# A change to a kernel

A Trainium2 kernel in Tile for eight cores. Each change is traced through the code before it is run; then its result is given, and at the end why.

## The inputs

From the reference program:

~~~python
D_MODEL = 1024
BATCH = 1
SEQ = 1024
DEPTH = 1
LRU_WIDTH = D_MODEL
LRU_HEADS = 16
LRU_BLOCK = LRU_WIDTH // LRU_HEADS
CONV_WIDTH = 4
CONV_LEFT = 2
RGLRU_C = 8.0
N_DIR = 2
N_HEADS = 16
N_KV_HEADS = 4
HEAD_DIM = 64
GROUP = N_HEADS // N_KV_HEADS
WINDOW = 128
BLOCK = 128
D_FF = ((8 * D_MODEL // 3 + 255) // 256) * 256
N_BRANCH = 2
Q_W = N_HEADS * HEAD_DIM
KV_W = N_KV_HEADS * HEAD_DIM
IN_W = 2 * LRU_WIDTH + Q_W + 2 * KV_W + N_BRANCH * D_MODEL
EPS = 1e-6
NEG_INF = -1e30
kernel_name = "hybrid_rglru_swa_gated_encoder"
_drawn_inputs = setup_float32
def setup_float32(seed: int = 0) -> dict:
    key = jax.random.key(0)
    ks = jax.random.split(key, 20)
    f32 = jnp.float32
    x = jax.random.normal(ks[0], (BATCH, SEQ, D_MODEL), f32)
    norm_mix_g = 1.0 + 0.05 * jax.random.normal(ks[1], (DEPTH, D_MODEL), f32)
    w_in = jax.random.normal(ks[2], (DEPTH, D_MODEL, IN_W), f32) * D_MODEL ** -0.5
    b_gate = 0.01 * jax.random.normal(ks[3], (DEPTH, N_BRANCH * D_MODEL), f32)
    conv_w = jax.random.normal(ks[4], (DEPTH, CONV_WIDTH, LRU_WIDTH), f32) * CONV_WIDTH ** -0.5
    conv_b = 0.01 * jax.random.normal(ks[5], (DEPTH, LRU_WIDTH), f32)
    u = jax.random.uniform(ks[6], (DEPTH, N_DIR, LRU_WIDTH), f32, minval=0.9, maxval=0.999)
    p = u ** (1.0 / RGLRU_C)
    lru_lambda = jnp.log(p) - jnp.log1p(-p)
    lru_wa = jax.random.normal(ks[7], (DEPTH, N_DIR, LRU_HEADS, LRU_BLOCK, LRU_BLOCK), f32) * LRU_BLOCK ** -0.5
    lru_ba = 0.01 * jax.random.normal(ks[8], (DEPTH, N_DIR, LRU_WIDTH), f32)
    lru_wx = jax.random.normal(ks[9], (DEPTH, N_DIR, LRU_HEADS, LRU_BLOCK, LRU_BLOCK), f32) * LRU_BLOCK ** -0.5
    lru_bx = 0.01 * jax.random.normal(ks[10], (DEPTH, N_DIR, LRU_WIDTH), f32)
    attn_sink = 0.5 * jax.random.normal(ks[11], (DEPTH, N_HEADS), f32)
    w_out = jax.random.normal(ks[12], (DEPTH, D_MODEL, D_MODEL), f32) * D_MODEL ** -0.5
    norm_ffn_g = 1.0 + 0.05 * jax.random.normal(ks[13], (DEPTH, D_MODEL), f32)
    w_ffn_in = jax.random.normal(ks[14], (DEPTH, D_MODEL, 2 * D_FF), f32) * D_MODEL ** -0.5
    w_ffn_out = jax.random.normal(ks[15], (DEPTH, D_FF, D_MODEL), f32) * D_FF ** -0.5
    norm_final_g = 1.0 + 0.05 * jax.random.normal(ks[16], (D_MODEL,), f32)
    return {"x": x, "norm_mix_g": norm_mix_g, "w_in": w_in, "b_gate": b_gate,
            "conv_w": conv_w, "conv_b": conv_b, "lru_lambda": lru_lambda,
            "lru_wa": lru_wa, "lru_ba": lru_ba, "lru_wx": lru_wx, "lru_bx": lru_bx,
            "attn_sink": attn_sink, "w_out": w_out, "norm_ffn_g": norm_ffn_g,
            "w_ffn_in": w_ffn_in, "w_ffn_out": w_ffn_out, "norm_final_g": norm_final_g}
def setup_float32(seed=0):
    import zlib
    import numpy as np
    out = dict(_drawn_inputs(seed))
    spreads = {}
    factors = {'b_gate': 40.222, 'lru_ba': 64.0, 'lru_bx': 50.899, 'attn_sink': 5.651}
    for name, (base, spread) in spreads.items():
        noise = np.random.default_rng([zlib.crc32(name.encode()), seed]).standard_normal(out[name].shape)
        drawn = base * np.exp(spread * noise) if base else spread * noise
        out[name] = __import__('jax').numpy.asarray(drawn.astype(out[name].dtype))
    for name, factor in factors.items():
        out[name] = (out[name] * factor).astype(out[name].dtype)
    return out
def setup_inputs():
    return {k: jnp.asarray(v).astype(jnp.bfloat16) for k, v in setup_float32(0).items()}
~~~

## The kernel

This version passes the check below.

~~~python
import numpy as np
import ml_dtypes
import concourse.bass as bass
import concourse.tile as tile
from concourse import mybir, dve_ops
F32 = mybir.dt.float32
BF = mybir.dt.bfloat16
ACT = mybir.ActivationFunctionType
ALU = mybir.AluOpType
ALL8 = ("core_a", "core_b", "hbm")
D = 1024
S = 1024
FF = 2816
EPS = 1e-6
GROUPS = [list(range(8))]
def input_shard_spec():
    return {
        "conv_w": (None, None, ALL8),
        "conv_b": (None, ALL8),
        "lru_lambda": (None, None, ALL8),
        "lru_wa": (None, None, ALL8, None, None),
        "lru_wx": (None, None, ALL8, None, None),
        "lru_ba": (None, None, ALL8),
        "lru_bx": (None, None, ALL8),
        "attn_sink": (None, ALL8),
    }
def _bias_table():
    q = np.arange(128)
    k = np.arange(384)
    dist = np.abs(q[:, None] + 128 - k[None, :]).astype(np.float64)
    slopes = np.exp2(-8.0 * (np.arange(16) + 1.0) / 16)
    out = -slopes[:, None, None] * dist[None]
    out = np.where(dist[None] <= 128, out, -1e30)
    return out.astype(np.float32).reshape(8, 2, 128, 384).transpose(0, 2, 1, 3).copy()
def kernel(tc: tile.TileContext, ins: dict, outs: list) -> None:
    nc = tc.nc
    out = outs[0]
    x = ins["x"]
    w_in = ins["w_in"]
    pid = nc.partition_id()
    ident_d = nc.inline_tensor(np.eye(128).astype(ml_dtypes.bfloat16), name="ident_tab")
    bias_d = nc.inline_tensor(_bias_table().reshape(1024, 768), name="bias_tab")
    def vcopy(o, i):
        nc.vector.tensor_copy(o, i)
    with (
        tc.tile_pool(name="wts", bufs=1) as wts,
        tc.tile_pool(name="const", bufs=1) as cst,
        tc.tile_pool(name="mm", bufs=4, space=bass.MemoryType.PSUM) as pmm,
        tc.tile_pool(name="pst", bufs=2, space=bass.MemoryType.PSUM) as pst,
        tc.tile_pool(name="psv", bufs=2, space=bass.MemoryType.PSUM) as psv,
    ):
        wfi_v = ins["w_ffn_in"][0].rearrange("(k p) c -> p k c", p=128)
        chunks = [(0, 512), (512, 512), (1024, 512), (1536, 512), (2048, 512), (2560, 256)]
        wfi = {}
        def wfi_load(pool, c):
            c0, n = chunks[c]
            loads = []
            for gu in range(2):
                t = pool.tile([128, 8, n], BF, name=f"wfi{c}_{gu}")
                loads.append(nc.sync.dma_start(out=t[:], in_=wfi_v[:, :, gu * FF + c0:gu * FF + c0 + n]))
                wfi[c, gu] = t
            return loads
        wout = wts.tile([128, 8, D], BF, name="wout")
        ident = cst.tile([128, 128], BF, name="ident")
        eps_t = cst.tile([128, 1], F32, name="eps_t")
        vec = cst.tile([128, 32], F32, name="vec")
        xown = cst.tile([128, D], BF, name="xown")
        gfin = cst.tile([128, D], BF, name="gfin")
        mrg = cst.tile([128, 8, 128], BF, name="mrg")
        mall = cst.tile([128, 8, 128], BF, name="mall")
        with (
            tc.tile_pool(name="p1", bufs=1) as p1,
            tc.manual_schedule(engines={mybir.EngineType.PE, mybir.EngineType.Activation}),
        ):
            xT = p1.tile([128, 8, S], BF, name="xT")
            wt = {n: p1.tile([128, 8, 128], BF, name="w" + n) for n in ("u", "g", "q", "kv", "z0", "z1")}
            bias = p1.tile([128, 2, 384], F32, name="bias")
            win_v = w_in[0].rearrange("(k p) c -> p k c", p=128)
            def wload(n, off, w=128, lo=0):
                nc.sync.dma_start(out=wt[n][:, :, lo:lo + w], in_=win_v[:, :, bass.ds(off, w)])
            rows = p1.tile([32, 128], BF, name="rows")
            nc.vector.memset(rows[:], 0.0)
            nc.vector.memset(eps_t[:], EPS)
            g = nc.gpsimd
            sc = nc.scalar
            sc.dma_start(out=ident[:], in_=ident_d[:, :])
            nc.scalar.preload_act_table_set("natural_log_exp_and_others")
            sc.dma_start(out=rows[0:8, :], in_=ins["norm_mix_g"][0].rearrange("(k p) -> k p", p=128))
            sc.dma_start(out=rows[21:23, :], in_=ins["lru_lambda"][0])
            sc.dma_start(out=rows[16:20, :], in_=ins["conv_w"][0])
            sc.dma_start(out=rows[20:21, :], in_=ins["conv_b"][:, :])
            g.dma_start(out=rows[23:25, :], in_=ins["lru_ba"][0])
            g.dma_start(out=rows[25:27, :], in_=ins["lru_bx"][0])
            g.dma_start(out=rows[27:29, :], in_=ins["b_gate"][0].rearrange("(b c) -> b c", b=2)[:, bass.ds(pid * 128, 128)])
            sc.dma_start(out=rows[8:16, :], in_=ins["norm_ffn_g"][0].rearrange("(k p) -> k p", p=128))
            xts = []
            def xload(t):
                xt = p1.tile([128, D], BF, name="xt", tag="xt", bufs=8)
                nc.sync.dma_start(out=xt[:], in_=x[0, t * 128:(t + 1) * 128, :])
                xts.append(xt)
            for t in range(6):
                xload(t)
            wload("u", pid * 128)
            xload(6)
            xload(7)
            gw = {}
            for d in range(2):
                for nm in ("a", "x"):
                    t = p1.tile([128, 128], BF, name=f"gw{nm}{d}")
                    nc.gpsimd.memset(t[:], 0.0)
                    for h in range(2):
                        g.dma_start(out=t[64 * h:64 * h + 64, 64 * h:64 * h + 64], in_=ins["lru_w" + nm][0, d, h])
                    gw[nm, d] = t
            sink = p1.tile([128, 2], BF, name="sink")
            g.dma_start(out=sink[:], in_=ins["attn_sink"][0].unsqueeze(0).to_broadcast([128, 2]))
            g.dma_start(out=gfin[:], in_=ins["norm_final_g"][:].unsqueeze(0).to_broadcast([128, D]))
            wload("g", pid * 128 + 1024)
            wload("q", pid * 128 + 2048)
            wload("kv", (pid // 2) * 64 + 3072, 64, 0)
            wload("kv", (pid // 2) * 64 + 3328, 64, 64)
            nc.sync.dma_start(out=bias[:].rearrange("p h k -> p (h k)"), in_=bias_d[bass.ds(pid * 128, 128), :])
            wload("z0", pid * 128 + 3584)
            wload("z1", pid * 128 + 4608)
            nc.sync.dma_start(out=xown[:], in_=x[0, bass.ds(pid * 128, 128), :])
            nc.sync.dma_start(out=wout[:], in_=ins["w_out"][0].rearrange("(k p) c -> p k c", p=128))
            for c in range(4):
                wfi_load(wts, c)
            pv_ = pst.tile([128, 32], BF, name="pvec", tag="pt")
            nc.tensor.transpose(pv_[:], rows[:], ident[0:32, 0:32])
            nc.vector.tensor_copy(vec[:], pv_[:])
            gmix = lambda k: vec[:, k:k + 1]
            hb = p1.tile([128, 6], F32, name="hb")
            sp = p1.tile([128, 8], F32, name="sp")
            c4 = p1.tile([128, 4], F32, name="c4")
            nsink = p1.tile([128, 2], F32, name="nsink")
            cdiag = [p1.tile([128, 128], BF, name=f"cd{k}") for k in range(4)]
            ss = p1.tile([128, 8], F32, name="ss")
            rstd = p1.tile([128, 8], F32, name="rstd")
            u = p1.tile([128, S + 8], BF, name="u")
            nc.vector.memset(u[:, 0:2], 0.0)
            nc.vector.memset(u[:, S + 2:S + 8], 0.0)
            def mmtile():
                return pmm.tile([128, 512], F32, name="ps", tag="mm")
            def proj(n, half):
                ps = mmtile()
                for k in range(8):
                    nc.tensor.matmul(ps[:], wt[n][:, k, :], xT[:, k, half * 512:half * 512 + 512],
                                     start=(k == 0), stop=(k == 7))
                return ps
            def u_proj(h):
                ps = proj("u", h)
                nc.scalar.activation(u[:, 2 + 512 * h:514 + 512 * h], ps[:], ACT.Copy)
            def stats(pr):
                ta = 2 * pr
                sq = p1.tile([128, D], BF, name="sq", tag="sq", bufs=2)
                nc.scalar.activation(sq[:], xts[ta][:], ACT.Square, accum_out=ss[:, ta:ta + 1])
                sq = p1.tile([128, D], BF, name="sq", tag="sq", bufs=2)
                nc.vector.custom_op(dve_ops.TENSOR_TENSOR_REDUCE, out=sq[:], in0=xts[ta + 1][:], in1=xts[ta + 1][:],
                                    s0=0.0, s1=1.0, accum_out=ss[:, ta + 1:ta + 2])
                rs = rstd[:, ta:ta + 2]
                nc.scalar.activation(rs, ss[:, ta:ta + 2], ACT.Ln, scale=1.0 / D, bias=eps_t[:])
                nc.scalar.activation(rs, rs, ACT.Exp, scale=-0.5)
                for t in (ta, ta + 1):
                    xs = p1.tile([128, D], BF, name="xs", tag="xs", bufs=4)
                    nc.vector.tensor_scalar_mul(xs[:], xts[t][:], rstd[:, t:t + 1])
                    xss.append(xs)
            xss = []
            xbanks = {}
            def x_transposes(t):
                if t % 4 == 0:
                    xbanks[t // 4] = [pmm.tile([128, 2, 512], BF, name="xps", tag="mm") for i in range(4)]
                tt = t % 4
                for k in range(8):
                    nc.tensor.transpose(xbanks[t // 4][k // 2][:, k % 2, tt * 128:tt * 128 + 128],
                                        xss[t][:, k * 128:k * 128 + 128], ident[:])
            def x_evac(half):
                for k in range(8):
                    dst = xT[:, k, half * 512:half * 512 + 512]
                    src = xbanks[half][k // 2][:, k % 2, :]
                    if k % 2 == 1:
                        nc.scalar.activation(dst, src, ACT.Copy, scale=gmix(k))
                    else:
                        nc.vector.tensor_scalar_mul(dst, src, gmix(k))
            stats(0)
            x_transposes(0)
            x_transposes(1)
            stats(1)
            x_transposes(2)
            x_transposes(3)
            stats(2)
            x_evac(0)
            stats(3)
            u_proj(0)
            for t in range(4, 8):
                x_transposes(t)
            x_evac(1)
            nc.scalar.activation(sp[:, 0:2], vec[:, 21:23], ACT.Abs)
            nc.scalar.activation(sp[:, 0:2], sp[:, 0:2], ACT.Exp, scale=-1.0)
            nc.scalar.activation(sp[:, 0:2], sp[:, 0:2], ACT.Ln, bias=1.0)
            nc.gpsimd.tensor_scalar(sp[:, 2:4], vec[:, 21:23], -1.0, 0.0, ALU.mult, ALU.max)
            nc.gpsimd.tensor_tensor(sp[:, 4:6], sp[:, 0:2], sp[:, 2:4], ALU.add)
            nc.gpsimd.tensor_scalar_mul(c4[:, 0:2], sp[:, 4:6], 4.0)
            nc.gpsimd.tensor_scalar_mul(c4[:, 2:4], sp[:, 4:6], -4.0)
            nc.gpsimd.tensor_scalar_mul(hb[:], vec[:, 23:29], 0.5)
            nc.gpsimd.tensor_scalar_mul(nsink[:], sink[:], -1.0)
            for k in range(4):
                nc.gpsimd.tensor_scalar_mul(cdiag[k][:], ident[:], vec[:, 16 + k:17 + k])
            u_proj(1)
            nc.scalar.preload_act_table_set("gelu_apprx_tanh_and_others")
            G = p1.tile([128, S], BF, name="G", tag="xt", bufs=8)
            t0 = p1.tile([128, S], BF, name="t0", tag="xt", bufs=8)
            t1 = p1.tile([128, S], BF, name="t1", tag="xt", bufs=8)
            uc = p1.tile([128, S], BF, name="uc")
            hsl = [slice(0, 512), slice(512, 1024)]
            def g_proj(h):
                ps = proj("g", h)
                nc.scalar.activation(G[:, hsl[h]], ps[:], ACT.Gelu_apprx_tanh)
            def conv(h):
                ps = mmtile()
                for k in range(4):
                    nc.tensor.matmul(ps[:], cdiag[k][:], u[:, 512 * h + k:512 * h + k + 512], start=(k == 0), stop=(k == 3))
                nc.scalar.activation(uc[:, hsl[h]], ps[:], ACT.Identity, bias=vec[:, 20:21])
            tr = [p1.tile([128, S], F32, name=f"tr{d}", tag="tr", bufs=2) for d in range(2)]
            iu = [p1.tile([128, S], BF, name=f"iu{d}") for d in range(2)]
            ti = [p1.tile([128, S], BF, name=f"ti{d}") for d in range(2)]
            a = [p1.tile([128, S], F32, name=f"a{d}") for d in range(2)]
            th = [p1.tile([128, S], F32, name=f"th{d}") for d in range(2)]
            def gate(d, h):
                sl = hsl[h]
                ps = mmtile()
                nc.tensor.matmul(ps[:], gw["a", d][:], uc[:, sl], start=True, stop=True)
                nc.scalar.activation(tr[d][:, sl], ps[:], ACT.Tanh, scale=0.5, bias=hb[:, d:d + 1])
                ps = mmtile()
                nc.tensor.matmul(ps[:], gw["x", d][:], uc[:, sl], start=True, stop=True)
                nc.scalar.activation(ti[d][:, sl], ps[:], ACT.Tanh, scale=0.5, bias=hb[:, 2 + d:3 + d])
                nc.vector.tensor_scalar_add(ti[d][:, sl], ti[d][:, sl], 1.0)
                nc.gpsimd.tensor_tensor(iu[d][:, sl], ti[d][:, sl], uc[:, sl], ALU.mult)
            conv(0)
            conv(1)
            q = p1.tile([128, S], BF, name="q", tag="xt", bufs=8)
            kk = p1.tile([128, S], BF, name="kk", tag="xt", bufs=8)
            vT = p1.tile([128, S], BF, name="vT", tag="xt", bufs=8)
            vn = p1.tile([128, 8, 64], BF, name="vn")
            def q_proj(h):
                ps = proj("q", h)
                nc.vector.tensor_scalar_mul(q[:, hsl[h]], ps[:], 0.125)
            def kv_proj(h):
                ps = proj("kv", h)
                nc.vector.tensor_copy(kk[0:64, hsl[h]], ps[0:64, :])
                nc.scalar.activation(kk[64:128, hsl[h]], ps[0:64, :], ACT.Copy)
                nc.scalar.activation(vT[64:128, hsl[h]], ps[64:128, :], ACT.Copy, scale=0.5)
            gate(0, 0)
            gate(0, 1)
            nc.scalar.activation(th[0][:], tr[0][:], ACT.Tanh, scale=c4[:, 0:1], bias=c4[:, 0:1])
            q_proj(0)
            gate(1, 0)
            gate(1, 1)
            nc.scalar.activation(th[1][:], tr[1][:], ACT.Tanh, scale=c4[:, 1:2], bias=c4[:, 1:2])
            kv_proj(0)
            g_proj(0)
            g_proj(1)
            nc.scalar.preload_act_table_set("exp_and_others")
            for d in range(2):
                a2 = p1.tile([128, S], F32, name=f"a2{d}", tag="tr", bufs=2)
                nc.scalar.activation(a[d][:], tr[d][:], ACT.Exp, scale=c4[:, 2 + d:3 + d], bias=c4[:, 2 + d:3 + d])
                for h in range(2):
                    nc.gpsimd.tensor_tensor(a2[:, hsl[h]], a[d][:, hsl[h]], a[d][:, hsl[h]], ALU.mult)
                    nc.vector.scalar_tensor_tensor(th[d][:, hsl[h]], a2[:, hsl[h]], 1.0, th[d][:, hsl[h]], ALU.add, ALU.mult)
                if d == 0:
                    q_proj(1)
                    kv_proj(1)
            pvt = pst.tile([128, 8, 64], BF, name="pvt", tag="pt")
            for t in range(8):
                nc.tensor.transpose(pvt[:, t, :], vT[64:128, t * 128:t * 128 + 128], ident[64:128, 64:128])
            nc.vector.tensor_copy(vn[:], pvt[:])
            sneg = [p1.tile([128, 385], F32, name=f"sneg{i}") for i in range(4)]
            for i in range(4):
                nc.gpsimd.tensor_copy(sneg[i][:, 384:385], nsink[:, i % 2:i % 2 + 1])
            nm = p1.tile([128, 16], F32, name="nm")
            den = p1.tile([128, 16], F32, name="den")
            rden = p1.tile([128, 16], F32, name="rden")
            pns, ptss, pos = {}, {}, {}
            def blk(b):
                lo, hi = (1 if b == 0 else 0), (2 if b == 7 else 3)
                return lo, hi, (hi - lo) * 128
            def s_part(b):
                lo, hi, n = blk(b)
                for hd in range(2):
                    j = b * 2 + hd
                    pr = slice(64 * hd, 64 * hd + 64)
                    psS = mmtile()
                    nc.tensor.matmul(psS[:, 0:n], q[pr, b * 128:b * 128 + 128],
                                     kk[pr, (b + lo - 1) * 128:(b + hi - 1) * 128], start=True, stop=True)
                    sn = sneg[(b % 2) * 2 + hd]
                    nc.vector.custom_op(dve_ops.TENSOR_TENSOR_REDUCE_ADD_MIN, out=sn[:, 384 - n:384], in0=psS[:, 0:n],
                                        in1=bias[:, hd, lo * 128:hi * 128], s0=nsink[:, hd:hd + 1], s1=-1.0,
                                        accum_out=nm[:, j:j + 1])
                    p = p1.tile([128, 385], BF, name="p", tag="p", bufs=3)
                    nc.scalar.activation(p[:, 384 - n:385], sn[:, 384 - n:385], ACT.Exp, scale=-1.0, bias=nm[:, j:j + 1],
                                         accum_out=den[:, j:j + 1])
                    nc.vector.reciprocal(rden[:, j:j + 1], den[:, j:j + 1])
                    pn = p1.tile([128, 384], BF, name="pn", tag="pn", bufs=4)
                    nc.vector.tensor_scalar_mul(pn[:, 384 - n:384], p[:, 384 - n:384], rden[:, j:j + 1])
                    pns[j] = pn
            def t_part(b):
                lo, hi, n = blk(b)
                ptp = pst.tile([128, 2, 3, 128], BF, name="ptp", tag="pt")
                pts = p1.tile([128, 2, 3, 128], BF, name="pts", tag="pts", bufs=2)
                nb = hi - lo
                for hd in range(2):
                    for c in range(nb):
                        o = 384 - n + c * 128
                        nc.tensor.transpose(ptp[:, hd, c, :], pns[2 * b + hd][:, o:o + 128], ident[:])
                nc.vector.tensor_copy(pts[:, :, 0:nb, :], ptp[:, :, 0:nb, :])
                ptss[b] = pts
            groups = [(0, 4), (4, 2), (6, 2)]
            yA = p1.tile([128, S], F32, name="yA", tag="tr", bufs=2)
            yb = [p1.tile([128, 512], F32, name="yb", tag="yb", bufs=2) for i in range(2)]
            def v_part(b):
                lo, hi, n = blk(b)
                nb = hi - lo
                gi = [i for i, (s, n_) in enumerate(groups) if s <= b < s + n_][0]
                g0, gn = groups[gi]
                if b == g0:
                    pos[gi] = psv.tile([128, 4, 128], F32, name="po", tag="pv")
                po = pos[gi]
                for hd in range(2):
                    for c in range(nb):
                        nc.tensor.matmul(po[64 * hd:64 * hd + 64, b - g0, :], vn[:, b + lo - 1 + c, :], ptss[b][:, hd, c, :],
                                         start=(c == 0), stop=(c == nb - 1))
                if b == g0 + gn - 1:
                    sl = slice(g0 * 128, (g0 + gn) * 128)
                    y = yb[gi % 2]
                    w = gn * 128
                    nc.vector.scalar_tensor_tensor(y[:, 0:w], t1[:, sl], 1.0, po[:, 0:gn, :].rearrange("p b t -> p (b t)"),
                                                   ALU.add, ALU.mult)
                    nc.vector.tensor_tensor(mrg[:, g0:g0 + gn, :].rearrange("p b t -> p (b t)"), y[:, 0:w], yA[:, sl], ALU.add)
            def z_proj(i, h):
                ps = proj(f"z{i}", h)
                nc.scalar.activation((t0, t1)[i][:, hsl[h]], ps[:], ACT.Tanh, scale=0.5, bias=hb[:, 4 + i:5 + i])
            s_part(0)
            s_part(1)
            z_proj(0, 0)
            t_part(0)
            s_part(2)
            v_part(0)
            z_proj(0, 1)
            t_part(1)
            nc.scalar.preload_act_table_set("sqrt_and_others")
            for d in range(2):
                nc.scalar.activation(th[d][:], th[d][:], ACT.Sqrt, scale=0.0625)
            nc.scalar.preload_act_table_set("exp_and_others")
            tg = G
            nc.vector.tensor_scalar_add(t0[:], t0[:], 1.0)
            nc.gpsimd.tensor_tensor(tg[:], t0[:], G[:], ALU.mult)
            for d in range(2):
                hh = th[d]
                nc.gpsimd.tensor_tensor(hh[:], hh[:], iu[d][:], ALU.mult)
                if d == 0:
                    nc.vector.tensor_tensor_scan(hh[:], a[d][:], hh[:], 0.0, ALU.mult, ALU.add)
                else:
                    nc.vector.tensor_tensor_scan(hh[:, ::-1], a[d][:, ::-1], hh[:, ::-1], 0.0, ALU.mult, ALU.add)
            for h in range(2):
                e = (nc.vector, nc.gpsimd)[h]
                e.tensor_tensor(yA[:, hsl[h]], th[0][:, hsl[h]], th[1][:, hsl[h]], ALU.add)
                e.tensor_tensor(yA[:, hsl[h]], yA[:, hsl[h]], tg[:, hsl[h]], ALU.mult)
            s_part(3)
            v_part(1)
            z_proj(1, 0)
            t_part(2)
            s_part(4)
            v_part(2)
            z_proj(1, 1)
            t_part(3)
            s_part(5)
            v_part(3)
            t_part(4)
            s_part(6)
            v_part(4)
            t_part(5)
            s_part(7)
            v_part(5)
            t_part(6)
            v_part(6)
            t_part(7)
            v_part(7)
        with tc.collective(replica_groups=GROUPS, shared_outs=[mall[:]], sems=1) as cc:
            (recv,) = cc.sems
            inc = cc.remote_dma_broadcast_einops(mall[:], mrg[:], remote_sem=recv, rearrange="R p S f -> S p R f")
            cc.wait_inc(recv, inc, acquire=[mall[:]])
        a2a = cc.last_trigger
        with tc.tile_pool(name="p2", bufs=1) as p2:
            wfo = p2.tile([128, 22, D], BF, name="wfo")
            wfo_v = ins["w_ffn_out"][0].rearrange("(k p) c -> p k c", p=128)
            def wfo_load(k0, k1):
                return [nc.sync.dma_start(out=wfo[:, k0:k1, :], in_=wfo_v[:, k0:k1, :])]
            lds = wfo_load(0, 4) + wfo_load(4, 8) + wfi_load(p2, 4) + wfo_load(8, 12) + wfi_load(p2, 5)
            lds += wfo_load(12, 16) + wfo_load(16, 22)
            for ld in lds:
                tc.add_manual_dep(ld.ins, a2a.ins.name, mybir.DependencyInfo(mybir.DependencyClass.Sync, mybir.DependencyReason.DATA))
            x2 = p2.tile([128, D], F32, name="x2")
            x2b = p2.tile([128, D], BF, name="x2b")
            x2T = p2.tile([128, 8, 128], BF, name="x2T")
            st = p2.tile([128, 8], F32, name="st")
            sq2 = p2.tile([128, D], BF, name="sq2")
            for h in range(2):
                sl = slice(512 * h, 512 * h + 512)
                ps = pmm.tile([128, 512], F32, name="ps", tag="mm")
                for r in range(8):
                    nc.tensor.matmul(ps[:], mall[:, r, :], wout[:, r, sl], start=(r == 0), stop=(r == 7))
                nc.vector.tensor_tensor(x2b[:, sl], ps[:], xown[:, sl], ALU.add)
                nc.vector.tensor_tensor(x2[:, sl], ps[:], xown[:, sl], ALU.add)
                pt2 = pst.tile([128, 4, 128], BF, name="pt2", tag="pt")
                for k in range(4):
                    nc.tensor.transpose(pt2[:, k, :], x2b[:, h * 512 + k * 128:h * 512 + k * 128 + 128], ident[:])
                for k in range(4):
                    nc.vector.tensor_scalar_mul(x2T[:, 4 * h + k, :], pt2[:, k, :], vec[:, 8 + 4 * h + k:9 + 4 * h + k])
            nc.scalar.activation(sq2[:], x2[:], ACT.Square, accum_out=st[:, 0:1])
            nc.scalar.activation(st[:, 1:2], st[:, 0:1], ACT.Sqrt, scale=1.0 / D, bias=eps_t[:])
            nc.vector.reciprocal(st[:, 2:3], st[:, 1:2])
            r2 = st[:, 2:3]
            hT = p2.tile([128, 22, 128], BF, name="hT")
            po2 = [psv.tile([128, 512], F32, name=f"po2{h}", tag="pv") for h in range(2)]
            def ffn_out(c0, n):
                for f in range(c0 // 128, (c0 + n) // 128):
                    for h in range(2):
                        nc.tensor.matmul(po2[h][:], hT[:, f, :], wfo[:, f, 512 * h:512 * h + 512],
                                         start=(f == 0), stop=(f == 21))
            prev = None
            for c, (c0, n) in enumerate(chunks):
                pg = pmm.tile([128, 512], F32, name="pg", tag="mm")
                for k in range(8):
                    nc.tensor.matmul(pg[:, 0:n], x2T[:, k, :], wfi[c, 0][:, k, :], start=(k == 0), stop=(k == 7))
                sg = p2.tile([128, 512], F32, name="sg", tag="sg", bufs=2)
                nc.scalar.activation(sg[:, 0:n], pg[:, 0:n], ACT.Silu, scale=r2)
                pu = pmm.tile([128, 512], F32, name="pu", tag="mm")
                for k in range(8):
                    nc.tensor.matmul(pu[:, 0:n], x2T[:, k, :], wfi[c, 1][:, k, :], start=(k == 0), stop=(k == 7))
                hb_ = p2.tile([128, 512], BF, name="hb_", tag="hb_", bufs=2)
                nc.vector.scalar_tensor_tensor(hb_[:, 0:n], pu[:, 0:n], r2, sg[:, 0:n], ALU.mult, ALU.mult)
                pt2 = pst.tile([128, 4, 128], BF, name="pt2", tag="pt")
                m = n // 128
                for k in range(m):
                    nc.tensor.transpose(pt2[:, k, :], hb_[:, k * 128:k * 128 + 128], ident[:])
                nc.vector.tensor_copy(hT[:, c0 // 128:c0 // 128 + m, :], pt2[:, 0:m, :])
                ffn_out(c0, n)
            x3 = p2.tile([128, D], F32, name="x3")
            for h in range(2):
                sl = slice(512 * h, 512 * h + 512)
                nc.vector.tensor_tensor(x3[:, sl], po2[h][:], x2[:, sl], ALU.add)
                nc.scalar.activation(sq2[:, sl], x3[:, sl], ACT.Square, accum_out=st[:, 3 + h:4 + h])
            nc.vector.tensor_tensor(st[:, 5:6], st[:, 3:4], st[:, 4:5], ALU.add)
            nc.scalar.activation(st[:, 6:7], st[:, 5:6], ACT.Sqrt, scale=1.0 / D, bias=eps_t[:])
            nc.vector.reciprocal(st[:, 7:8], st[:, 6:7])
            ob = p2.tile([128, D], BF, name="ob")
            nc.vector.scalar_tensor_tensor(ob[:], x3[:], st[:, 7:8], gfin[:], ALU.mult, ALU.mult)
            oall = p2.tile([128, 8, D], BF, name="oall")
            with tc.collective(replica_groups=GROUPS, shared_outs=[oall[:]], sems=1) as cc:
                (recv,) = cc.sems
                inc = cc.remote_dma_broadcast_einops(oall[:], ob[:], remote_sem=recv, repeat="R p f -> S p R f")
                cc.wait_inc(recv, inc, acquire=[oall[:]])
            ov = out[0].rearrange("(r p) c -> p r c", p=128)
            nc.sync.dma_start(out=ov[:, 0:4, :], in_=oall[:, 0:4, :])
            nc.scalar.dma_start(out=ov[:, 4:8, :], in_=oall[:, 4:8, :])
~~~

## The check

Each version is built for the chip and then run in the instruction-level simulator with its race detector on. The run must end, and the outputs must be finite and agree with the reference within bounds. A version can fail by a data race, a semaphore race, a deadlock, NaN or inf, wrong values, a read of memory that it has not written, or a refusal by the build. The simulator fills memory that was never written with NaN and refuses most reads of bytes that still belong to an earlier tile. Tile gives a tile its slot at its first write; tiles of one tag take their slots in the order in which the code first writes them, while other ready work may be reordered; a deadlock over slots is found when the kernel is built. The race detector takes semaphore waits and drains, with what follows from them, as order. Queue order serves between TensorE's matmuls and transposes, except in the row-tile case below; on another engine it does not order a compute instruction's write after an earlier compute instruction's read, whatever the distance. It also counts as data races, when nothing orders them, two engines on one PSUM bank and 32-partition quadrant, reads included; two matmuls from different row tiles of one tiling mode into one bank and quadrant; and two Pool instructions in which different Q7 cores both read or both write the same 16 partitions, the cores being counted from each operand's start partition. A wait on an engine's compute instruction covers its earlier compute instructions. Most reads of SBUF or PSUM bytes last written under another tensor's name are refused, padding included.

## Change 1, to the kernel above

~~~diff
--- before.py
+++ after.py
@@ -82,27 +82,38 @@
             nc.vector.memset(rows[:], 0.0)
             nc.vector.memset(eps_t[:], EPS)
             g = nc.gpsimd
-            sc = nc.scalar
-            sc.dma_start(out=ident[:], in_=ident_d[:, :])
+            sy = nc.sync
             nc.scalar.preload_act_table_set("natural_log_exp_and_others")
-            sc.dma_start(out=rows[0:8, :], in_=ins["norm_mix_g"][0].rearrange("(k p) -> k p", p=128))
-            sc.dma_start(out=rows[21:23, :], in_=ins["lru_lambda"][0])
-            sc.dma_start(out=rows[16:20, :], in_=ins["conv_w"][0])
-            sc.dma_start(out=rows[20:21, :], in_=ins["conv_b"][:, :])
-            g.dma_start(out=rows[23:25, :], in_=ins["lru_ba"][0])
-            g.dma_start(out=rows[25:27, :], in_=ins["lru_bx"][0])
-            g.dma_start(out=rows[27:29, :], in_=ins["b_gate"][0].rearrange("(b c) -> b c", b=2)[:, bass.ds(pid * 128, 128)])
-            sc.dma_start(out=rows[8:16, :], in_=ins["norm_ffn_g"][0].rearrange("(k p) -> k p", p=128))
             xts = []
             def xload(t):
                 xt = p1.tile([128, D], BF, name="xt", tag="xt", bufs=8)
                 nc.sync.dma_start(out=xt[:], in_=x[0, t * 128:(t + 1) * 128, :])
                 xts.append(xt)
-            for t in range(6):
-                xload(t)
-            wload("u", pid * 128)
+            g.dma_start(out=rows[16:20, :], in_=ins["conv_w"][0])
+            g.dma_start(out=rows[20:21, :], in_=ins["conv_b"][:, :])
+            g.dma_start(out=rows[23:25, :], in_=ins["lru_ba"][0])
+            g.dma_start(out=rows[25:27, :], in_=ins["lru_bx"][0])
+            g.dma_start(out=rows[27:29, :], in_=ins["b_gate"][0].rearrange("(b c) -> b c", b=2)[:, bass.ds(pid * 128, 128)])
+            xload(0)
+            sy.dma_start(out=ident[:], in_=ident_d[:, :])
+            xload(1)
+            xload(2)
+            xload(3)
+            sy.dma_start(out=rows[0:8, :], in_=ins["norm_mix_g"][0].rearrange("(k p) -> k p", p=128))
+            xload(4)
+            sy.dma_start(out=rows[8:16, :], in_=ins["norm_ffn_g"][0].rearrange("(k p) -> k p", p=128))
+            xload(5)
+            sy.dma_start(out=rows[21:23, :], in_=ins["lru_lambda"][0])
             xload(6)
             xload(7)
+            wload("u", pid * 128)
+            wload("q", pid * 128 + 2048)
+            wload("kv", (pid // 2) * 64 + 3072, 64, 0)
+            wload("kv", (pid // 2) * 64 + 3328, 64, 64)
+            nc.sync.dma_start(out=bias[:].rearrange("p h k -> p (h k)"), in_=bias_d[bass.ds(pid * 128, 128), :])
+            wload("z0", pid * 128 + 3584)
+            wload("z1", pid * 128 + 4608)
+            wload("g", pid * 128 + 1024)
             gw = {}
             for d in range(2):
                 for nm in ("a", "x"):
@@ -114,13 +125,6 @@
             sink = p1.tile([128, 2], BF, name="sink")
             g.dma_start(out=sink[:], in_=ins["attn_sink"][0].unsqueeze(0).to_broadcast([128, 2]))
             g.dma_start(out=gfin[:], in_=ins["norm_final_g"][:].unsqueeze(0).to_broadcast([128, D]))
-            wload("g", pid * 128 + 1024)
-            wload("q", pid * 128 + 2048)
-            wload("kv", (pid // 2) * 64 + 3072, 64, 0)
-            wload("kv", (pid // 2) * 64 + 3328, 64, 64)
-            nc.sync.dma_start(out=bias[:].rearrange("p h k -> p (h k)"), in_=bias_d[bass.ds(pid * 128, 128), :])
-            wload("z0", pid * 128 + 3584)
-            wload("z1", pid * 128 + 4608)
             nc.sync.dma_start(out=xown[:], in_=x[0, bass.ds(pid * 128, 128), :])
             nc.sync.dma_start(out=wout[:], in_=ins["w_out"][0].rearrange("(k p) c -> p k c", p=128))
             for c in range(4):
@@ -141,15 +145,33 @@
             nc.vector.memset(u[:, S + 2:S + 8], 0.0)
             def mmtile():
                 return pmm.tile([128, 512], F32, name="ps", tag="mm")
-            def proj(n, half):
-                ps = mmtile()
+            def proj(n, half, pool=pmm, tag="mm"):
+                ps = pool.tile([128, 512], F32, name="ps", tag=tag)
                 for k in range(8):
                     nc.tensor.matmul(ps[:], wt[n][:, k, :], xT[:, k, half * 512:half * 512 + 512],
                                      start=(k == 0), stop=(k == 7))
                 return ps
-            def u_proj(h):
-                ps = proj("u", h)
+            def u_proj(h, *a):
+                ps = proj("u", h, *a)
                 nc.scalar.activation(u[:, 2 + 512 * h:514 + 512 * h], ps[:], ACT.Copy)
+            q = p1.tile([128, S], BF, name="q")
+            kk = p1.tile([128, S], BF, name="kk")
+            vT = p1.tile([128, S], BF, name="vT")
+            vn = p1.tile([128, 8, 64], BF, name="vn")
+            hsl = [slice(0, 512), slice(512, 1024)]
+            def q_proj(h, *a):
+                ps = proj("q", h, *a)
+                nc.vector.tensor_scalar_mul(q[:, hsl[h]], ps[:], 0.125)
+            def kv_proj(h, *a):
+                ps = proj("kv", h, *a)
+                nc.vector.tensor_copy(kk[0:64, hsl[h]], ps[0:64, :])
+                nc.vector.tensor_copy(kk[64:128, hsl[h]], ps[0:64, :])
+                nc.vector.tensor_scalar_mul(vT[64:128, hsl[h]], ps[64:128, :], 0.5)
+            def vn_part(h):
+                pvt = pst.tile([128, 4, 64], BF, name="pvt", tag="pt")
+                for t in range(4):
+                    nc.tensor.transpose(pvt[:, t, :], vT[64:128, (4 * h + t) * 128:(4 * h + t + 1) * 128], ident[64:128, 64:128])
+                nc.vector.tensor_copy(vn[:, 4 * h:4 * h + 4, :], pvt[:])
             def stats(pr):
                 ta = 2 * pr
                 sq = p1.tile([128, D], BF, name="sq", tag="sq", bufs=2)
@@ -189,11 +211,6 @@
             x_transposes(3)
             stats(2)
             x_evac(0)
-            stats(3)
-            u_proj(0)
-            for t in range(4, 8):
-                x_transposes(t)
-            x_evac(1)
             nc.scalar.activation(sp[:, 0:2], vec[:, 21:23], ACT.Abs)
             nc.scalar.activation(sp[:, 0:2], sp[:, 0:2], ACT.Exp, scale=-1.0)
             nc.scalar.activation(sp[:, 0:2], sp[:, 0:2], ACT.Ln, bias=1.0)
@@ -205,13 +222,19 @@
             nc.gpsimd.tensor_scalar_mul(nsink[:], sink[:], -1.0)
             for k in range(4):
                 nc.gpsimd.tensor_scalar_mul(cdiag[k][:], ident[:], vec[:, 16 + k:17 + k])
+            stats(3)
+            u_proj(0, pst, "pt")
+            q_proj(0, psv, "pv")
+            for t in range(4, 8):
+                x_transposes(t)
+            x_evac(1)
+            kv_proj(0, psv, "pv")
             u_proj(1)
-            nc.scalar.preload_act_table_set("gelu_apprx_tanh_and_others")
+            nc.scalar.preload_act_table_set("exp_and_others")
             G = p1.tile([128, S], BF, name="G", tag="xt", bufs=8)
             t0 = p1.tile([128, S], BF, name="t0", tag="xt", bufs=8)
             t1 = p1.tile([128, S], BF, name="t1", tag="xt", bufs=8)
             uc = p1.tile([128, S], BF, name="uc")
-            hsl = [slice(0, 512), slice(512, 1024)]
             def g_proj(h):
                 ps = proj("g", h)
                 nc.scalar.activation(G[:, hsl[h]], ps[:], ACT.Gelu_apprx_tanh)
@@ -219,10 +242,10 @@
                 ps = mmtile()
                 for k in range(4):
                     nc.tensor.matmul(ps[:], cdiag[k][:], u[:, 512 * h + k:512 * h + k + 512], start=(k == 0), stop=(k == 3))
-                nc.scalar.activation(uc[:, hsl[h]], ps[:], ACT.Identity, bias=vec[:, 20:21])
+                nc.vector.tensor_scalar_add(uc[:, hsl[h]], ps[:], vec[:, 20:21])
             tr = [p1.tile([128, S], F32, name=f"tr{d}", tag="tr", bufs=2) for d in range(2)]
-            iu = [p1.tile([128, S], BF, name=f"iu{d}") for d in range(2)]
-            ti = [p1.tile([128, S], BF, name=f"ti{d}") for d in range(2)]
+            iu = [p1.tile([128, S], BF, name=f"iu{d}", tag="xt", bufs=8) for d in range(2)]
+            ti = [p1.tile([128, S], BF, name=f"ti{d}", tag="xt", bufs=8) for d in range(2)]
             a = [p1.tile([128, S], F32, name=f"a{d}") for d in range(2)]
             th = [p1.tile([128, S], F32, name=f"th{d}") for d in range(2)]
             def gate(d, h):
@@ -237,42 +260,14 @@
                 nc.gpsimd.tensor_tensor(iu[d][:, sl], ti[d][:, sl], uc[:, sl], ALU.mult)
             conv(0)
             conv(1)
-            q = p1.tile([128, S], BF, name="q", tag="xt", bufs=8)
-            kk = p1.tile([128, S], BF, name="kk", tag="xt", bufs=8)
-            vT = p1.tile([128, S], BF, name="vT", tag="xt", bufs=8)
-            vn = p1.tile([128, 8, 64], BF, name="vn")
-            def q_proj(h):
-                ps = proj("q", h)
-                nc.vector.tensor_scalar_mul(q[:, hsl[h]], ps[:], 0.125)
-            def kv_proj(h):
-                ps = proj("kv", h)
-                nc.vector.tensor_copy(kk[0:64, hsl[h]], ps[0:64, :])
-                nc.scalar.activation(kk[64:128, hsl[h]], ps[0:64, :], ACT.Copy)
-                nc.scalar.activation(vT[64:128, hsl[h]], ps[64:128, :], ACT.Copy, scale=0.5)
-            gate(0, 0)
-            gate(0, 1)
-            nc.scalar.activation(th[0][:], tr[0][:], ACT.Tanh, scale=c4[:, 0:1], bias=c4[:, 0:1])
-            q_proj(0)
-            gate(1, 0)
-            gate(1, 1)
-            nc.scalar.activation(th[1][:], tr[1][:], ACT.Tanh, scale=c4[:, 1:2], bias=c4[:, 1:2])
-            kv_proj(0)
-            g_proj(0)
-            g_proj(1)
-            nc.scalar.preload_act_table_set("exp_and_others")
-            for d in range(2):
+            def th_part(d):
+                nc.scalar.activation(th[d][:], tr[d][:], ACT.Tanh, scale=c4[:, d:d + 1], bias=c4[:, d:d + 1])
+            def a_part(d):
                 a2 = p1.tile([128, S], F32, name=f"a2{d}", tag="tr", bufs=2)
                 nc.scalar.activation(a[d][:], tr[d][:], ACT.Exp, scale=c4[:, 2 + d:3 + d], bias=c4[:, 2 + d:3 + d])
                 for h in range(2):
                     nc.gpsimd.tensor_tensor(a2[:, hsl[h]], a[d][:, hsl[h]], a[d][:, hsl[h]], ALU.mult)
                     nc.vector.scalar_tensor_tensor(th[d][:, hsl[h]], a2[:, hsl[h]], 1.0, th[d][:, hsl[h]], ALU.add, ALU.mult)
-                if d == 0:
-                    q_proj(1)
-                    kv_proj(1)
-            pvt = pst.tile([128, 8, 64], BF, name="pvt", tag="pt")
-            for t in range(8):
-                nc.tensor.transpose(pvt[:, t, :], vT[64:128, t * 128:t * 128 + 128], ident[64:128, 64:128])
-            nc.vector.tensor_copy(vn[:], pvt[:])
             sneg = [p1.tile([128, 385], F32, name=f"sneg{i}") for i in range(4)]
             for i in range(4):
                 nc.gpsimd.tensor_copy(sneg[i][:, 384:385], nsink[:, i % 2:i % 2 + 1])
@@ -328,62 +323,87 @@
                     for c in range(nb):
                         nc.tensor.matmul(po[64 * hd:64 * hd + 64, b - g0, :], vn[:, b + lo - 1 + c, :], ptss[b][:, hd, c, :],
                                          start=(c == 0), stop=(c == nb - 1))
-                if b == g0 + gn - 1:
-                    sl = slice(g0 * 128, (g0 + gn) * 128)
-                    y = yb[gi % 2]
-                    w = gn * 128
-                    nc.vector.scalar_tensor_tensor(y[:, 0:w], t1[:, sl], 1.0, po[:, 0:gn, :].rearrange("p b t -> p (b t)"),
-                                                   ALU.add, ALU.mult)
-                    nc.vector.tensor_tensor(mrg[:, g0:g0 + gn, :].rearrange("p b t -> p (b t)"), y[:, 0:w], yA[:, sl], ALU.add)
+            def combine(gi):
+                g0, gn = groups[gi]
+                po = pos[gi]
+                sl = slice(g0 * 128, (g0 + gn) * 128)
+                y = yb[gi % 2]
+                w = gn * 128
+                nc.vector.scalar_tensor_tensor(y[:, 0:w], t1[:, sl], 1.0, po[:, 0:gn, :].rearrange("p b t -> p (b t)"),
+                                               ALU.add, ALU.mult)
+                nc.vector.tensor_tensor(mrg[:, g0:g0 + gn, :].rearrange("p b t -> p (b t)"), y[:, 0:w], yA[:, sl], ALU.add)
             def z_proj(i, h):
                 ps = proj(f"z{i}", h)
                 nc.scalar.activation((t0, t1)[i][:, hsl[h]], ps[:], ACT.Tanh, scale=0.5, bias=hb[:, 4 + i:5 + i])
+            def sqrt_part():
+                for d in range(2):
+                    nc.scalar.activation(th[d][:], th[d][:], ACT.Sqrt, scale=0.0625)
+                    hh = th[d]
+                    nc.gpsimd.tensor_tensor(hh[:], hh[:], iu[d][:], ALU.mult)
+                    if d == 0:
+                        nc.vector.tensor_tensor_scan(hh[:], a[d][:], hh[:], 0.0, ALU.mult, ALU.add)
+                    else:
+                        nc.vector.tensor_tensor_scan(hh[:, ::-1], a[d][:, ::-1], hh[:, ::-1], 0.0, ALU.mult, ALU.add)
+            def tg_part(h):
+                nc.vector.tensor_scalar_add(t0[:, hsl[h]], t0[:, hsl[h]], 1.0)
+                nc.gpsimd.tensor_tensor(G[:, hsl[h]], t0[:, hsl[h]], G[:, hsl[h]], ALU.mult)
+            def yA_part(h):
+                e = (nc.vector, nc.gpsimd)[h]
+                e.tensor_tensor(yA[:, hsl[h]], th[0][:, hsl[h]], th[1][:, hsl[h]], ALU.add)
+                e.tensor_tensor(yA[:, hsl[h]], yA[:, hsl[h]], G[:, hsl[h]], ALU.mult)
+            gate(0, 0)
+            gate(0, 1)
+            th_part(0)
+            vn_part(0)
             s_part(0)
+            gate(1, 0)
+            gate(1, 1)
+            th_part(1)
+            q_proj(1)
+            a_part(0)
             s_part(1)
-            z_proj(0, 0)
+            kv_proj(1)
             t_part(0)
+            a_part(1)
+            vn_part(1)
             s_part(2)
             v_part(0)
-            z_proj(0, 1)
             t_part(1)
-            nc.scalar.preload_act_table_set("sqrt_and_others")
-            for d in range(2):
-                nc.scalar.activation(th[d][:], th[d][:], ACT.Sqrt, scale=0.0625)
-            nc.scalar.preload_act_table_set("exp_and_others")
-            tg = G
-            nc.vector.tensor_scalar_add(t0[:], t0[:], 1.0)
-            nc.gpsimd.tensor_tensor(tg[:], t0[:], G[:], ALU.mult)
-            for d in range(2):
-                hh = th[d]
-                nc.gpsimd.tensor_tensor(hh[:], hh[:], iu[d][:], ALU.mult)
-                if d == 0:
-                    nc.vector.tensor_tensor_scan(hh[:], a[d][:], hh[:], 0.0, ALU.mult, ALU.add)
-                else:
-                    nc.vector.tensor_tensor_scan(hh[:, ::-1], a[d][:, ::-1], hh[:, ::-1], 0.0, ALU.mult, ALU.add)
-            for h in range(2):
-                e = (nc.vector, nc.gpsimd)[h]
-                e.tensor_tensor(yA[:, hsl[h]], th[0][:, hsl[h]], th[1][:, hsl[h]], ALU.add)
-                e.tensor_tensor(yA[:, hsl[h]], yA[:, hsl[h]], tg[:, hsl[h]], ALU.mult)
+            z_proj(0, 0)
             s_part(3)
             v_part(1)
+            t_part(2)
+            nc.scalar.preload_act_table_set("gelu_apprx_tanh_and_others")
+            g_proj(0)
+            g_proj(1)
+            nc.scalar.preload_act_table_set("sqrt_and_others")
+            sqrt_part()
+            nc.scalar.preload_act_table_set("exp_and_others")
+            v_part(2)
+            s_part(4)
             z_proj(1, 0)
-            t_part(2)
-            s_part(4)
-            v_part(2)
-            z_proj(1, 1)
             t_part(3)
+            tg_part(0)
             s_part(5)
             v_part(3)
+            z_proj(0, 1)
             t_part(4)
+            tg_part(1)
+            yA_part(0)
+            yA_part(1)
+            combine(0)
             s_part(6)
             v_part(4)
+            z_proj(1, 1)
             t_part(5)
             s_part(7)
             v_part(5)
             t_part(6)
+            combine(1)
             v_part(6)
             t_part(7)
             v_part(7)
+            combine(2)
         with tc.collective(replica_groups=GROUPS, shared_outs=[mall[:]], sems=1) as cc:
             (recv,) = cc.sems
             inc = cc.remote_dma_broadcast_einops(mall[:], mrg[:], remote_sem=recv, rearrange="R p S f -> S p R f")
~~~

### Trace

**Step 1. Hunks in order.**
- Loads: `sc` goes, `sy = nc.sync` comes. `ident` and `rows` 0:8, 8:16, 21:23 load from SP; `rows` 16:20 and 20:21 from Pool. The order of `xload` and `wload` changes.
- `proj` takes a pool and a tag. `q`, `kk`, `vT` leave tag "xt" and are declared early. `kv_proj` evacuates on VectorE only. `vn_part(h)` makes half-size `pvt` tiles.
- The `sp`/`c4`/`hb`/`nsink`/`cdiag` block moves before `stats(3)`. `u_proj(0)` goes to "pt"; `q_proj(0)` and `kv_proj(0)` go to "pv".
- The conv bias moves to VectorE. `iu` and `ti` join tag "xt", bufs=8.
- `th_part`, `a_part`, `combine`, `sqrt_part`, `tg_part`, `yA_part` become functions, and the main sequence is rewritten with new table preloads.

**Step 2. Rows and names.** Does every byte of `rows` still get its data? Ranges 0:8, 8:16, 16:20, 20:21, 21:23, 23:25, 25:27 and 27:29 each have one `dma_start`, and 29:32 keep the memset zeros. The memset precedes all of them in the code, so each DMA carries a dependency on it. No `sc.` use remains. `hsl`, `q`, `kk`, `vT`, `vn` are defined before the first `q_proj(0, psv, "pv")`; `yA`, `yb`, `t1` exist before `combine` is called. The starred `*a` is local to its functions and does not disturb the list `a`.

**Step 3. Space.** Three standalone tiles of 2048 bytes are added (6144), and four of 2048 leave for the shared tag (8192). SBUF falls by 2048 bytes per partition. PSUM stays at 4 + 2 + 2 = 8 banks; the new [128,512] F32 tiles in "pt" and "pv" are 2048 bytes, exactly one bank.

**Step 4. Tag "xt".** The first eight slots hold `xts`. First writes after that, in code order: `ti0`, `iu0`, `ti1`, `iu1`, `t0` (`z_proj(0,0)`), `G` (`g_proj(0)`), `t1` (`z_proj(1,0)`). Seven tiles meet eight slots, so none waits on another of the seven. Each waits only for an `xts` tile, whose last reader is `tensor_scalar_mul(xs[:], xts[t][:], ...)` in `stats`, long before. `iu0` on Pool needs only `ti0` and `uc`, so no circle forms with the ACT order.

Partial writes: could a half be read before it exists? `tg_part(0)` reads `t0` and `G` half 0, after `z_proj(0,0)` and both `g_proj`. `tg_part(1)` follows `z_proj(0,1)`. Both are covered.

**Step 5. Tag "tr", two slots.** `tr0`, `tr1`, `a20`, `a21`, `yA`. `a20` takes `tr0`'s slot after `th_part(0)` and the Exp of `a_part(0)`, which precede the Pool multiply. `a21` likewise follows `tr1`'s last read. `yA` takes the slot of `a20`, whose last reader is the `scalar_tensor_tensor` in `a_part(0)`. No reader of an old tile comes after the new first write.

**Step 6. Tag "pv", two slots.** Order: q half 0, kv half 0, `pos[0]` (`v_part(0)`), `pos[1]` (`v_part(4)`), `pos[2]` (`v_part(6)`). Splitting `combine` out raises a deadlock question, since PE is held to code order. `pos[2]` needs `pos[0]` released by `combine(0)`, which stands before `s_part(6)` and `v_part(4)`. `combine(0)` needs `t1[:, 0:512]`, from `z_proj(1,0)`, and `yA`, from `yA_part`; all PE work feeding those is earlier. `combine(1)` reads `t1[:, 512:768]`; `z_proj(1,1)` stands before `t_part(5)`, hence before it. `combine(2)` is last. The FFN's two `po2` tiles follow with everything released. No cycle is left.

**Step 7. Tags "pt" and "mm".** "pt": `pvec`, u half 0, `pvt`, `ptp0`, `pvt`, `ptp1`, and so on; each is evacuated by an instruction printed right after its PE writes. "mm": half 0 of the transposes takes four slots, freed by `x_evac(0)` before `x_transposes(4)`. `u_proj(0)` and `q_proj(0)` avoid "mm", so they do not hold it. Each later `mmtile` is read immediately in code by ACT or VectorE.

**Step 8. Attention order.** Does every S block find its keys?
- `s_part(0)`: `kk` 0:256. `s_part(1)`: 0:384. `s_part(2)`: 128:512. All half 0, from `kv_proj(0)`.
- `s_part(3)`: 256:640; `kv_proj(1)` is earlier. `s_part(4)`: `q` column 512; `q_proj(1)` is earlier.
- `v_part(2)` reads `vn` 1..3; `v_part(3)` reads 2..4, and `vn_part(1)` stands before `s_part(2)`. `v_part(7)` reads 6, 7.

"pn" has four slots, so `s_part(b)` needs `t_part(b-2)` done: s2/t0, s3/t1, s4/t2, s5/t3, s6/t4, s7/t5 all stand in that order. "pts" has two, so `t_part(b)` needs `v_part(b-2)`: t2/v0, t3/v1, t4/v2, t5/v3, t6/v4, t7/v5 hold as well.

**Step 9. New VectorE operands.** `tensor_copy(kk[64:128, ...], ps[0:64, :])` moves data from start partition 0 to 64. It has one PSUM input and a bf16 SBUF output. The Trainium skill's Vector engine page models input and output start quadrants separately and gives a hang only for two SBUF inputs in different quadrants; this instruction has no SBUF input. The start partitions are 0 and 64 with 64 rows. That the builder takes the shift on VectorE is not printed, so a small doubt stays. The conv add reads one PSUM tensor and a [128,1] scalar, which is legal. Removing ACT from the kv bank leaves a single engine reading it.

**Step 10. Row tiles and banks.** The two heads in `s_part` use row tiles 0 and 64, each with its own `mmtile`, so no bank is shared. `vn_part` transposes all come from partitions 64:128 into one `pvt`, a single row tile. Its slot's earlier users are evacuated first, and the release wait orders them. Each transpose writes 64 bf16, an even count, so the PSUM page's two-slot transpose rule does no damage.

**Step 11. Activation tables.** Under `natural_log_exp_and_others`: Square, Ln, Exp, Abs, Copy. After `u_proj(1)`, `exp_and_others`: Tanh and Exp only, and the Scalar page puts tanh in that set. The gelu window holds just the two `g_proj`, the sqrt window just two Sqrt, and then exp returns for the remaining s and z parts. ACT is in `manual_schedule`, so these windows keep their contents.

**Step 12. Arithmetic.** `sqrt_part` does Sqrt, multiply and scan per direction, as before, on `th` already scaled by `a_part(d)`. `conv(0)` reads `u` up to column 514, which comes from `u_proj(1)`, already issued. `yA_part` splits halves over VectorE and Pool, with `G` used in place and no alias `tg`. `yb[0]` is written again at gi=2, after its reader in `combine(0)`, a dependency by the same tile. The added Pool operands start at partition 0 and cover 128 partitions, so each core stays on its own 16.

**Step 13. Weighing.** No fault was met. The riskiest new access is PE's reuse of "pv" for `pos[1]` and `pos[2]` now that evacuation is deferred; `combine(0)` standing before `v_part(4)` and `combine(1)` before `v_part(6)` closes it. The remaining doubt is the VectorE partition shift. The forecast is that the version passes.

Verdict before the run: it passes the check (chance of passing: 85 in 100).

### Result

The version passed the check.

## Why change 1 passed

A near version read memory that it had not written, or went out of bounds:

~~~text
concourse.bass_interp.WorkerFailure: Worker process crashed during simulation: 1 (exit code 1), 2 (exit code 1), 3 (exit code 1), 4 (exit code 1), 5 (exit code 1), 6 (exit code 1), 7 (exit code 1), 8 (exit code 1)
Worker 1 raised RuntimeError: Attempt to read data for sbuf tensor yA_452 (id: 96) accessed memory that's potentially conflicting with
- tr1_420 (line 246, id: 80)
(The other workers' errors are in this exception's `raised`, and on stderr.)
~~~

From that version to this one:

~~~diff
--- before.py
+++ after.py
@@ -324,11 +324,13 @@
                         nc.tensor.matmul(po[64 * hd:64 * hd + 64, b - g0, :], vn[:, b + lo - 1 + c, :], ptss[b][:, hd, c, :],
                                          start=(c == 0), stop=(c == nb - 1))
-                if b == g0 + gn - 1:
-                    sl = slice(g0 * 128, (g0 + gn) * 128)
-                    y = yb[gi % 2]
-                    w = gn * 128
-                    nc.vector.scalar_tensor_tensor(y[:, 0:w], t1[:, sl], 1.0, po[:, 0:gn, :].rearrange("p b t -> p (b t)"),
-                                                   ALU.add, ALU.mult)
-                    nc.vector.tensor_tensor(mrg[:, g0:g0 + gn, :].rearrange("p b t -> p (b t)"), y[:, 0:w], yA[:, sl], ALU.add)
+            def combine(gi):
+                g0, gn = groups[gi]
+                po = pos[gi]
+                sl = slice(g0 * 128, (g0 + gn) * 128)
+                y = yb[gi % 2]
+                w = gn * 128
+                nc.vector.scalar_tensor_tensor(y[:, 0:w], t1[:, sl], 1.0, po[:, 0:gn, :].rearrange("p b t -> p (b t)"),
+                                               ALU.add, ALU.mult)
+                nc.vector.tensor_tensor(mrg[:, g0:g0 + gn, :].rearrange("p b t -> p (b t)"), y[:, 0:w], yA[:, sl], ALU.add)
             def z_proj(i, h):
                 ps = proj(f"z{i}", h)
@@ -390,4 +392,5 @@
             yA_part(0)
             yA_part(1)
+            combine(0)
             s_part(6)
             v_part(4)
@@ -397,7 +400,9 @@
             v_part(5)
             t_part(6)
+            combine(1)
             v_part(6)
             t_part(7)
             v_part(7)
+            combine(2)
         with tc.collective(replica_groups=GROUPS, shared_outs=[mall[:]], sems=1) as cc:
             (recv,) = cc.sems
~~~

The change moves the LRU tail (`sqrt_part`, `yA_part`) later than before: `yA_part(0)` and `yA_part(1)` now stand after `t_part(4)`, so after `v_part(3)`. `yA` shares tag "tr" with the `tr` and `a2` tiles, and nothing but the two `yA_part` calls writes it. The merge that reads `yA[:, sl]` must therefore follow them. `combine(0)` stands directly after `yA_part(1)`, and `combine(1)` and `combine(2)` come later still, so every merge reads written bytes.

In the near version the same two VectorE lines sat inside `v_part` under `if b == g0 + gn - 1:`. For group `(0, 4)` they ran in `v_part(3)`, ahead of `yA_part`. The message matches: a read of `yA_452` meets bytes that still belong to `tr1_420`. It does not name the reading instruction, but the code leaves only the `tensor_tensor` into `mrg`: the other reads of `yA`, inside `yA_part`, each follow a write of the same half. Tile orders a read after the writes already in the code, and here none existed yet. The rule comes from the check's text and the message: most reads of bytes under an earlier tile's name are refused, this one included.

In the kernel before the change the merge inside `v_part` was safe, because the `yA` loop stood before `s_part(3)`, hence before `v_part(3)`.

The trace in hindsight. The forecast was right, but the deciding risk was only brushed. Step 6 notes that `combine(0)` needs "`yA`, from `yA_part`" and treats it as a deadlock matter; Step 2 checks only that the name exists.

Step 13 names the wrong risk and gives a wrong reason: "`combine(0)` standing before `v_part(4)` and `combine(1)` before `v_part(6)` closes it". Both orders stand in the code, but `pos[1]` takes a slot freed by the q and kv evacuations, and `pos[2]` needs only `combine(0)`, before `v_part(6)`.

Step 5's "`yA` takes the slot of `a20`" is a guess; the near version's message puts `yA` on `tr1`'s bytes. The conclusion there stands.

Step 9 left the VectorE partition shift open; the pass settles it for build and simulator, not for a chip (not run).

To carry over. When a change moves a tile's producer later in the code, find every consumer, including one hidden inside a helper's last-trip branch, and check that the call which triggers it still comes after the write.
